# A change to a kernel

A Trainium2 kernel in raw Bass. Each change is traced through the code before it is run; then its result is given, and at the end why.

## The inputs

From the reference program:

~~~python
D_MODEL = 1024
BATCH = 1
SEQ = 512
DEPTH = 1
PLE_DIM = 256
M_HEADS = 4
M_HEAD_DIM = 128
M_WIDTH = M_HEADS * M_HEAD_DIM
M_CONV = 4
M_CHUNK = 64
DA_HEADS = 4
DA_HEAD_DIM = 64
DA_V_DIM = 2 * DA_HEAD_DIM
DA_QK_WIDTH = DA_HEADS * 2 * DA_HEAD_DIM
DA_WIDTH = DA_HEADS * DA_V_DIM
Q_BLOCK = 128
REL_BUCKETS = 32
REL_MAX_DIST = 128
D_FF = 2816
FFN_CONV = 3
N_BRANCHES = 2
EPS = 1e-6
NEG_BIG = -1e30
SPLITS = (M_WIDTH, M_WIDTH, M_WIDTH, M_WIDTH, M_HEADS, M_HEADS,
          DA_QK_WIDTH, DA_QK_WIDTH, DA_WIDTH, N_BRANCHES * D_MODEL)
IN_COLS = sum(SPLITS)
_first_inputs = first_inputs
DEPTH_2 = 2
N_MIXERS = 3
BLOCK = 128
NORM_EPS = 1e-6
SB_HEADS = 16
SB_HEAD_DIM = 64
SB_WIDTH = SB_HEADS * SB_HEAD_DIM
MLA_HEADS = 8
MLA_NOPE_DIM = 128
MLA_ROPE_DIM = 64
MLA_QK_DIM = MLA_NOPE_DIM + MLA_ROPE_DIM
MLA_V_DIM = 128
MLA_Q_RANK = 256
MLA_KV_RANK = 128
MLA_WIDTH = MLA_HEADS * MLA_V_DIM
ROPE_THETA = 10000.0
SWA_HEADS = 16
SWA_KV_HEADS = 4
SWA_HEAD_DIM = 64
H_A = 8
def setup_inputs(seed=0):
    out = dict(first_inputs(seed))
    for name, value in second_inputs(seed + 1).items():
        if name != "x":
            out[name + "_2"] = value
    for name, value in third_inputs(seed + 2).items():
        if name != "x":
            out[name + "_3"] = value
    return out
def setup_inputs(seed=0):
    import zlib
    import numpy as np
    out = dict(_drawn_inputs(seed))
    spreads = {}
    factors = {'m_conv_b': 7.518,
     'norm_ple_g': 8.0,
     'l0_norm_2': 8.0,
     'l1_norm_2': 8.0,
     'l1_q_a_norm_2': 8.0,
     'l1_kv_a_norm_2': 8.0,
     'l1_q_head_norm_2': 8.0,
     'l1_k_head_norm_2': 8.0,
     'norm_post_g_3': 23.424,
     'b_ada_3': 8.0,
     'norm_pre_g_3': 8.0,
     'sgu_ln_g_3': 6.527,
     'sgu_ln_b_3': 6.444,
     'sgu_b_3': 6.519,
     'fox_b_f_3': 3.939,
     'gnorm_a_g_3': 5.737,
     'gnorm_b_g_3': 5.94}
    for name, (base, spread) in spreads.items():
        noise = np.random.default_rng([zlib.crc32(name.encode()), seed]).standard_normal(out[name].shape)
        drawn = base * np.exp(spread * noise) if base else spread * noise
        out[name] = __import__('jax').numpy.asarray(drawn.astype(out[name].dtype))
    for name, factor in factors.items():
        out[name] = (out[name] * factor).astype(out[name].dtype)
    return out
~~~

## The kernel

This version passes the check below. Parts that the changes do not touch are left out, as marked.

~~~python
from contextlib import ExitStack
import numpy as np
import concourse.bass as bass
from concourse import mybir
F32 = mybir.dt.float32
F32R = mybir.dt.float32r
ALU = mybir.AluOpType
ACT = mybir.ActivationFunctionType
AX = mybir.AxisListType
P = 128
S = 512
D = 1024
DT = D // P
NQ = S // P
# ... lines 15 to 17 left out
CH = FT // 2
# ... lines 19 to 22 left out
SB_HEADS, SB_D = 16, 64
SB_PAIRS = SB_HEADS // 2
# ... lines 25 to 31 left out
BLK = [S - P * i for i in range(NQ)]
OFF = [0, 512, 896, 1152]
ZOFF = [0, 512, 1024, 896]
STRIPS = sum(BLK)
# ... lines 36 to 56 left out
G_SBV = G_PGATE + 4
G_SBG, G_SBQK, G_OUT2 = G_SBV + 4, G_SBV + 8, G_SBV + 16
# ... lines 59 to 66 left out
def build(nc, x_in, p_in, par_in, con_in, hot_in, rows_in, sguw_in, w_in, ada_in, rel_tmp, out, stage):
    with ExitStack() as ctx:
# ... lines 69 to 71 left out
        def sem(name):
            if name not in sems:
                sems[name] = ctx.enter_context(nc.semaphore(name))
            return sems[name]
        X = sb("X", [P, DT, S])
        HH = sb("HH", [P, DT, S], F32R)
        HL = sb("HL", [P, DT, S], F32R)
        YH = sb("YH", [P, DT, S], F32R)
        YL = sb("YL", [P, DT, S], F32R)
# ... lines 81 to 86 left out
        LBH = sb("LBH", [P, STRIPS], F32R)
        LBL = sb("LBL", [P, STRIPS], F32R)
# ... lines 89 to 91 left out
        PS = ctx.enter_context(nc.psum_tensor("PS", [P, 8, S], F32))
        PSF = PS[:, :, :].rearrange("p b n -> p (b n)")
# ... lines 94 to 101 left out
        class Carve:
# ... lines 103 to 109 left out
            def tiles(self, k, n=S):
                return self(k * n).rearrange("p (k n) -> p k n", k=k)
        a = Carve(ARENA_N - 9 * S)
        NT, NRS = a.tiles(8), a(S)
        a = Carve()
        VM, OG, QB, KB = a.tiles(NQ, M_W), a.tiles(4), a.tiles(2), a.tiles(2)
        AMB, ARG, CQ, HB = a(STRIPS), a(STRIPS), a.tiles(2), a.tiles(2)
# ... lines 117 to 119 left out
        VD, BT, QB_, KB_ = a.tiles(NQ, DA_W), a.tiles(4), a.tiles(2), a.tiles(2)
        SS, AJ, AT, HB_ = a.tiles(4), a.tiles(2), a.tiles(2), a.tiles(2)
        SQB_, RSB_, TB_, HOT = a(S), a(S), a(S), a(2 * NREL)
        a = Carve()
        GS, MIX, MT = a.tiles(4), a.tiles(8), a.tiles(2)
        a = Carve()
        CV, GE, GT = a.tiles(4), a.tiles(2), a.tiles(2)
        ada_at = a.at
        ADA = [a(2048) for _ in range(3)]
        PIN = a.tiles(2)
        ACC = ARENA[:, ada_at:ada_at + DT * S].rearrange("p (k n) -> p k n", k=DT)
        a = Carve()
        PPR, PSG = a.tiles(8), a.tiles(2)
        a = Carve()
        SV, SG, SQ_, SK_ = a.tiles(NQ, D), a.tiles(8), a.tiles(2), a.tiles(2)
        AZ, LB, ST = [a(STRIPS) for _ in range(2)], [a(STRIPS) for _ in range(2)], a(S)
        a = Carve()
        LV, LG, SQR = a.tiles(NQ, D), a.tiles(8), a.tiles(4)
        RAW = QKT0 = a.tiles(4)
        QKT = [QKT0, a.tiles(4)]
        RK, KBASE = a(S), a(S)
        PB, PT = a.tiles(2), a.tiles(2)
# ... lines 142 to 144 left out
        UG, VGT, FV = a.tiles(4), a.tiles(NQ, 512), a.tiles(NQ, 512)
        LNB, SGW, SGB = a.tiles(2), a(1024).rearrange("p (h i) -> p h i", h=8), a(512).rearrange("p (q i) -> p q i", q=4)
        YA, YB = a.tiles(4), a.tiles(4)
        FQ, FK = a.tiles(2), a.tiles(2)
        PB_, PT_ = a.tiles(2), a.tiles(2)
# ... lines 150 to 153 left out
        def psb(b, rows=slice(0, P)):
            return PS[rows, b, :]
# ... lines 156 to 207 left out
        def _(pool):
            def low(g, s):
                pool.wait_ge(sem("w_hi"), g + 1)
                nc.gpsimd.tensor_tensor(WL[s][:, :], WT[s][:, :], WH[s][:, :].bitcast(F32),
                                        ALU.subtract).then_inc(sem("w_lo"), 1)
# ... lines 213 to 219 left out
        def _(pe):
            n = dict(phase=0, sq=0, h=0, pending=False)
            tiles = [0]
# ... lines 223 to 226 left out
            def open_panel(g):
                pe.wait_ge(sem("w_lo"), g + 1)
                return g
            def take():
                t = tiles[0]
                tiles[0] += 1
                b = t % 2
                if t >= 2:
                    pe.wait_ge(sem(f"a_free{b}"), t // 2)
                return b
            def exact3(o, w, r, first, last):
                i0 = nc.tensor.matmul(o, w[0], r[0], start=first, stop=False, skip_group_check=True)
                nc.tensor.matmul(o, w[0], r[1], start=False, stop=False, skip_group_check=True)
                i2 = nc.tensor.matmul(o, w[1], r[0], start=False, stop=last, skip_group_check=True)
                return i0, i2
            def wtile(s, kt, ncol, k, c0, c1, base=0):
                w = lambda t: t[s][:, base + k * ncol + c0:base + k * ncol + c1]
                return w(WH), w(WL)
            def used(g, i0):
                if not (isinstance(g, int) and g == 0):
                    i0.then_inc(sem("w_used"), 1)
            def feature_tiles(g, s, kt, ncol, rh, rl, cols, base=0, first_of_panel=True, bank=None, done="a_done"):
                for j, c in enumerate(cols):
                    b = take() if bank is None else bank(j)
                    for k in range(kt):
                        if kt == DT:
                            h_tile(k)
                        i0, i2 = exact3(psb(b), wtile(s, kt, ncol, k, c, c + P, base), (rh(k), rl(k)), k == 0, k == kt - 1)
                        if first_of_panel and j == 0 and k == 0:
                            used(g, i0)
                    i2.then_inc(sem(done), 1)
            def token_tiles(g, s, kt, ncol, width, nt):
                per = S // width
                for t0 in range(0, NQ, per):
                    for c in range(0, ncol, width):
                        b = take()
                        for q in range(per):
                            tok = slice(P * (t0 + q), P * (t0 + q + 1))
                            for k in range(kt):
                                h_tile(k)
                                i0, i2 = exact3(PS[:, b, q * width:(q + 1) * width], (nt[0][:, k, tok], nt[1][:, k, tok]),
                                                wtile(s, kt, ncol, k, c, c + width), k == 0, k == kt - 1)
                                if t0 == 0 and c == 0 and q == 0 and k == 0:
                                    used(g, i0)
                        i2.then_inc(sem("a_done"), 1)
            h_hi, h_lo = (lambda k: HH[:, k, :]), (lambda k: HL[:, k, :])
# ... lines 273 to 290 left out
            def panel_h(g):
                open_panel(g)
                feature_tiles(g, g % 2, 8, 256, h_hi, h_lo, (0, P))
            def v_panel(g):
                open_panel(g)
                token_tiles(g, g % 2, 8, 256, 256, (HH, HL))
            def out_gemm(g0, ready=True):
                for g in range(g0, g0 + 4):
                    open_panel(g)
                    feature_tiles(g, g % 2, 8, 256, y_hi, y_lo, (0, P))
# ... lines 301 to 306 left out
            open_panel(G_IF)
            feature_tiles(G_IF, G_IF % 2, 8, P, h_hi, h_lo, (0,))
            for g in (G_VM, G_VM + 1):
                v_panel(g)
            for g in (G_OG, G_OG + 1):
                panel_h(g)
# ... lines 313 to 317 left out
            panel_h(G_MQK)
            pe.wait_ge(sem("u_ready"), 2)
            for h in range(M_HEADS):
# ... lines 321 to 329 left out
                for i in range(NQ + 1):
                    if i == 2:
                        if h < M_HEADS - 1:
                            panel_h(G_MQK + h + 1)
# ... lines 334 to 363 left out
            panel_h(G_DQK)
            pe.wait_ge(sem("relrow_ready"), 1)
            for h in range(DA_HEADS):
                pe.wait_ge(sem("dqk_ready"), 2 * (h + 1))
                for step in range(NQ + 2):
                    if step == 1:
                        if h < DA_HEADS - 1:
                            panel_h(G_DQK + h + 1)
# ... lines 372 to 408 left out
            for jp in range(4):
                for q in range(2):
                    panel_h(G_MERGE + 3 * jp + q)
                g = open_panel(G_MERGE + 3 * jp + 2)
                ym = lambda k, o=0: YH[:, k + o, :]
                for j in range(2):
                    for br in range(2):
                        feature_tiles(g, g % 2, 4, 256, lambda k: YH[:, 4 * br + k, :], lambda k: YL[:, 4 * br + k, :],
# ... lines 417 to 420 left out
            def ffn(g0, ada_on):
                t0 = tiles[0]
                def up(c, par_g):
                    for q in range(4):
                        g = g0 + (3 * c - 1 if not (isinstance(c, int) and c == 0) else 0) + q // 2
                        s = (par_g + q // 2) % 2
                        if q % 2 == 0:
                            open_panel(g)
# ... lines 429 to 432 left out
                        for k in range(8):
                            h_tile(k)
                            i0, i2 = exact3(psb(b), wtile(s, 8, 256, k, P * (q % 2), P * (q % 2) + P), (h_hi(k), h_lo(k)), k == 0, k == 7)
                            if q % 2 == 0 and k == 0:
                                used(g, i0)
                        i2.then_inc(sem("a_done"), 1)
                down0 = n.get("down", 0)
                b0 = (8 * CH + 4) * (down0 // CH)
                def down(c, s, last=False):
                    g = g0 + 3 * c + 4 - (2 if last else 0)
                    open_panel(g)
                    pe.wait_ge(sem("g_ready"), down0 + c + 1)
                    for j in range(8):
                        b = 4 + j % 4
                        pe.wait_ge(sem("b_read"), b0 + 8 * c + j + 1)
                        for k in range(2):
                            i0, i2 = exact3(psb(b), wtile(s, 2, D, k, P * j, P * j + P), (YH[:, k, :], YL[:, k, :]), k == 0, k == 1)
                            if j == 0 and k == 0:
                                used(g, i0)
                        i2.then_inc(sem("b_done"), 1)
# ... lines 453 to 476 left out
                tiles[0] = t0 + 4 * CH
# ... lines 478 to 482 left out
            open_panel(G_PLE)
            feature_tiles(G_PLE, G_PLE % 2, 2, D, lambda k: YH[:, 2 + k, :], lambda k: YL[:, 2 + k, :], [P * j for j in range(8)])
            norm()
            for g in range(G_PGATE, G_PGATE + 4):
                panel_h(g)
                if g > G_PGATE:
                    square(2 * (g - G_PGATE) - 2)
                    square(2 * (g - G_PGATE) - 1)
            norm(first=6, ready=False)
            if stage == 2:
                return
            norm()
            for g in range(G_SBV, G_SBV + 4):
                v_panel(g)
            for g in range(G_SBG, G_SBG + 4):
                panel_h(g)
            panel_h(G_SBQK)
            pe.wait_ge(sem("conr_ready"), 1)
            for p in range(SB_PAIRS):
                pe.wait_ge(sem("sqk_ready"), 2 * (p + 1))
                if p:
                    pe.wait_ge(sem("so_read"), 2 * p)
                for i in (0, 1, 3, 2):
                    for e in range(2):
                        b0, r = 2 + 3 * e, slice(64 * e, 64 * e + 64)
                        z = PSF[:, S * b0 + ZOFF[i]:S * b0 + ZOFF[i] + BLK[i]]
                        nc.tensor.matmul(z, SK_[r, p % 2, P * i:P * (i + 1)], SQ_[r, p % 2, P * i:S], start=i != 3, stop=False,
                                         skip_group_check=True)
                for e in range(2):
                    for i in range(NQ):
                        o = S * (2 + 3 * e) + ZOFF[i]
# ... lines 514 to 531 stand in the diff
                        w = 2 * p + e
                        m = nc.tensor.matmul(PS[64 * e:64 * e + 64, 2 + 3 * e, P * i:S], SV[:, i, 64 * w:64 * w + 64],
                                             AZ[e][:, ZOFF[i]:ZOFF[i] + BLK[i]], start=i == 0, stop=i == NQ - 1, skip_group_check=True)
                        if i == NQ - 1:
                            m.then_inc(sem("so_ready"), 1)
            pe.wait_ge(sem("sy_ready"), SB_PAIRS)
            end_phase()
            out_gemm(G_OUT2)
            if stage == 3:
                return
            def attention(w, score, pb, pt, vcols, out_ap, out_free, meanwhile=None):
                for step in range(NQ + 2):
                    if step == 2 and meanwhile:
                        meanwhile()
                    if step < NQ:
                        v = NQ * w + step
                        if v >= 2:
                            pe.wait_ge(sem("pe_exp"), n["att"] + v - 1)
                        score(step, PS[:, 2 + step % 2, 0:P * (step + 1)]).then_inc(sem("s_ready"), 1)
                    if 1 <= step <= NQ:
                        j = step - 1
                        v = NQ * w + j
                        pe.wait_ge(sem("pn_ready"), n["att"] + v + 1)
                        if v >= 2:
                            pe.wait_ge(sem("pt_ready"), n["att"] + v - 1)
                        for kb in range(j + 1):
                            m = nc.tensor.transpose(PS[:, 4 + j % 2, P * kb:P * (kb + 1)], pb[:, j % 2, P * kb:P * (kb + 1)], IDENT)
                        m.then_inc(sem("ptr_ready"), 1)
                    if step >= 2:
# ... lines 561 to 569 left out
            open_panel(G_LAT)
            feature_tiles(G_LAT, G_LAT % 2, 8, 256, h_hi, h_lo, (0, P))
            open_panel(G_LAT + 1)
            feature_tiles(G_LAT + 1, (G_LAT + 1) % 2, 8, 256, h_hi, h_lo, (0, P))
            for g in range(G_MLG, G_MLG + 4):
                panel_h(g)
            for k0, k1 in ((0, 2), (2, 3)):
                b = take()
# ... lines 578 to 580 left out
                m.then_inc(sem("a_done"), 1)
            pe.wait_ge(sem("lat_ready"), 1)
            open_panel(G_MLV)
            s = G_MLV % 2
            for t in range(NQ):
                for c in range(2):
                    b = take()
                    i0, i2 = exact3(psb(b), (HH[:, 2, P * t:P * (t + 1)], HL[:, 2, P * t:P * (t + 1)]),
                                    (WH[s][:, S * c:S * (c + 1)], WL[s][:, S * c:S * (c + 1)]), True, True)
                    if t == 0 and c == 0:
                        used(G_MLV, i0)
                    i2.then_inc(sem("a_done"), 1)
            def mla_head(h):
                g = open_panel(G_MLH + h)
                s = g % 2
                feature_tiles(g, s, 2, 256, h_hi, h_lo, (0, P))
                feature_tiles(g, s, 1, P, lambda k: HH[:, 2, :], lambda k: HL[:, 2, :], (0,), base=512, first_of_panel=False)
                pe.wait_ge(sem("hsq_ready"), 3 * (h + 1))
                b = take()
                nc.tensor.matmul(psb(b), ONES, SQR[:, 2, :], start=True, stop=False)
                nc.tensor.matmul(psb(b), ONES[0:64, :], SQR[0:64, 3, :], start=False, stop=True).then_inc(sem("a_done"), 1)
                b = take()
# ... lines 603 to 606 left out
                m.then_inc(sem("a_done"), 1)
# ... lines 608 to 632 left out
            for g in (G_U, G_U + 1):
                panel_h(g)
            for g in (G_VG, G_VG + 1, G_FV, G_FV + 1):
                v_panel(g)
            open_panel(G_FF)
            feature_tiles(G_FF, G_FF % 2, 8, P, h_hi, h_lo, (0,))
            pe.wait_ge(sem("ln_ready"), NQ)
            pe.wait_ge(sem("sgw_ready"), 1)
            for q in range(4):
                b = take()
# ... lines 643 to 647 left out
                m.then_inc(sem("a_done"), 1)
            panel_h(G_FQK)
            pe.wait_ge(sem("ncum_ready"), 1)
            for p in range(FOX_HEADS // 2):
                pe.wait_ge(sem("fqk_ready"), 2 * (p + 1))
                for e in range(2):
# ... lines 654 to 663 left out
                    attention(w, score, PB_, PT_, lambda kb: FV[:, kb, 64 * w:64 * w + 64],
                              lambda j: PS[64 * e:64 * e + 64, 6 + p % 2, P * j:P * (j + 1)], out_free,
                              meanwhile=(lambda: panel_h(G_FQK + p + 1)) if e == 0 and p < FOX_HEADS // 2 - 1 else None)
            for q in range(2):
                b = take()
# ... lines 669 to 671 left out
                m.then_inc(sem("a_done"), 1)
# ... lines 673 to 679 left out
        def _(act):
            n = dict(phase=0, nt=0, ms=0, att=0, x=0)
            tiles = [0]
# ... lines 683 to 686 left out
            def f(o, i, fn, **kw):
                return nc.scalar.activation(o, i, fn, **kw)
            def high(g, s):
# ... lines 690 to 692 left out
                nc.scalar.copy(WH[s][:, :], WT[s][:, :]).then_inc(sem("w_hi"), 1)
            def next_panel(g):
                if g + 1 < n_panels:
                    high(g + 1, (g + 1) % 2)
            def take():
                t = tiles[0]
                tiles[0] += 1
                act.wait_ge(sem("a_done"), t + 1)
                return t % 2
            def skip(k):
                tiles[0] += k
            def free(i, b):
                i.then_inc(sem(f"a_free{b}"), 1)
# ... lines 706 to 712 left out
            def norm(src=X, first=0, split=True, shift=None):
# ... lines 714 to 718 left out
                f(NRS, psb(3), ACT.Sqrt, scale=1.0 / D, bias=par("eps")).then_inc(sem("root_ready"), 1)
                if split:
                    for k in range(DT):
                        act.wait_ge(sem("nt_ready"), n["nt"] + k + 1)
                        if shift is None:
                            i = nc.scalar.copy(HH[:, k, :], NT[:, k, :])
# ... lines 725 to 728 left out
            def out_gemm(g0, src=X, **kw):
                for q in range(4):
                    next_panel(g0 + q)
# ... lines 732 to 735 left out
            def v_panel(g, dst, c0):
                next_panel(g)
                for q in range(2):
                    b = take()
                    free(nc.scalar.copy(dst[:, 2 * q:2 * q + 2, c0:c0 + 256], PS[:, b, :].rearrange("p (t n) -> p t n", t=2)), b)
            def gate_panel(g, dst, fn):
                next_panel(g)
                for q in range(2):
                    b = take()
                    free(f(dst[q], psb(b), fn), b)
# ... lines 746 to 750 left out
            next_panel(G_IF)
            skip(1)
            act.wait_ge(sem("az_ready"), 1)
            f(LROW[4][0:4, :], LROW[4][0:4, :], ACT.Exp, scale=-1.0)
# ... lines 755 to 761 left out
            nc.scalar.copy(COLS[:, 32:48], PS[:, 7, 0:16]).then_inc(sem("ucol_ready"), 1)
            next_panel(G_MQK)
# ... lines 764 to 768 left out
            def m_root():
                act.wait_ge(sem("mms"), n.setdefault("mms", 0) + 1)
                n["mms"] += 1
                f(RSB, psb(7), ACT.Sqrt, scale=1.0 / P, bias=par("eps")).then_inc(sem("mrs_ready"), 1)
            silus(0)
            for h in range(M_HEADS):
                act.wait_ge(sem("eg_mm"), h + 1)
                f(EGB, psb(7), ACT.Exp).then_inc(sem("eg_ready"), 1)
                for i in range(NQ):
                    act.wait_ge(sem("arg_ready"), NQ * h + i + 1)
                    f(ARG[:, OFF[i]:OFF[i] + BLK[i]], ARG[:, OFF[i]:OFF[i] + BLK[i]], ACT.Exp).then_inc(sem("dm_ready"), 1)
                if h < M_HEADS - 1:
                    next_panel(G_MQK + h + 1)
# ... lines 782 to 794 left out
            f(COLS[:, 25:27], COLS[:, 25:27], ACT.Exp).then_inc(sem("lame_ready"), 1)
# ... lines 796 to 799 left out
            def qk_copy(g, Q, K, w, name, scale=1.0):
                next_panel(g)
                for dst, sc in ((Q, scale), (K, 1.0)):
                    b = take()
                    f(dst[:, w % 2, :], psb(b), ACT.Copy, scale=sc).then_inc(sem(f"a_free{b}"), 1)
                act.drain().then_inc(sem(name), 2)
            def d_root():
# ... lines 807 to 809 left out
                f(RSB_, psb(7), ACT.Sqrt, scale=1.0 / (P * c), bias=par("eps_da")).then_inc(sem("drs_ready"), 1)
            def at_copy(v, j):
                act.wait_ge(sem("tr_ready"), v + 1)
                nc.scalar.copy(AT[:, j % 2, 0:P * (j + 1)], PS[:, 4 + j % 2, 0:P * (j + 1)]).then_inc(sem("at_ready"), 1)
            qk_copy(G_DQK, QB_, KB_, 0, "dqk_ready")
            for h in range(DA_HEADS):
                for step in range(NQ + 2):
                    if step == 1:
                        if h < DA_HEADS - 1:
                            qk_copy(G_DQK + h + 1, QB_, KB_, h + 1, "dqk_ready")
                        if h:
                            d_root()
                    if step < NQ:
                        j = step
                        for c in range(2):
# ... lines 825 to 827 left out
                            f(sl, sl, ACT.Exp, bias=COLS[:, 16 + u % 4:17 + u % 4],
# ... lines 829 to 837 left out
            for jp in range(4):
# ... lines 839 to 841 left out
                next_panel(G_MERGE + 3 * jp + 2)
# ... lines 843 to 846 left out
            def ffn(g0, conv):
                t0 = tiles[0]
                e0 = n.setdefault("ge", 0)
                v0 = n.setdefault("cv", 0)
                def mid(c):
                    for q in range(2):
# ... lines 853 to 855 left out
                        else:
                            act.wait_ge(sem("a_done"), t0 + 4 * c + q + 1)
                            b = (t0 + q) % 2
                            free(f(GE[:, q, :], psb(b), ACT.Silu), b)
                def hi(k, gk):
# ... lines 861 to 863 left out
                    nc.scalar.copy(WH[s][:, :], WT[s][:, :]).then_inc(sem("w_hi"), 1)
# ... lines 865 to 885 left out
                next_panel(g0 + 3 * CH - 1)
                tiles[0] = t0 + 4 * CH
                n["ge"] = e0 + 2 * CH
                if conv:
                    n["cv"] = v0 + 2 * CH
            f(COLS[:, 8:16], PAR[:, POFF["c"]:POFF["c"] + 8], ACT.Silu).then_inc(sem("c_ready"), 1)
            ffn(G_FFN1, True)
            if stage == 1:
                return
            next_panel(G_PLE)
            for j in range(8):
                b = take()
                free(nc.scalar.copy(PPR[:, j, :], psb(b)), b)
            norm()
            for q in range(4):
                next_panel(G_PGATE + q)
                for e in range(2):
                    k = 2 * q + e
                    b = take()
                    if k >= 2:
                        act.wait_ge(sem("pg_used"), k - 1)
                    f(PSG[:, e, :], psb(b), ACT.Sigmoid).then_inc(sem(f"a_free{b}"), 1)
                    act.drain().then_inc(sem("pg_ready"), 1)
                if q:
                    squares(X, 2 * q - 2, 2 * q)
            norm(first=6, split=False)
            if stage == 2:
                return
            norm()
            for q in range(4):
                v_panel(G_SBV + q, SV, 256 * q)
            for q in range(4):
# ... lines 918 to 938 stand in the diff
                return
            def attention(w, pb, pt, scale, meanwhile=None):
                for step in range(NQ + 2):
                    if step == 2 and meanwhile:
                        meanwhile()
                    if step < NQ:
                        v = n["att"] + NQ * w + step
                        act.wait_ge(sem("nm_ready"), v + 1)
                        if NQ * w + step >= 2:
                            act.wait_ge(sem("ptr_ready"), v - 1)
                        f(pb[:, step % 2, 0:P * (step + 1)], PS[:, 2 + step % 2, 0:P * (step + 1)], ACT.Exp, scale=scale(step),
                          bias=COLS[:, 16 + step:17 + step], accum_out=COLS[:, step:step + 1]).then_inc(sem("pe_exp"), 1)
                    if step >= 2:
                        j = step - 2
                        act.wait_ge(sem("ptr_ready"), n["att"] + NQ * w + j + 1)
                        nc.scalar.copy(pt[:, j % 2, 0:P * (j + 1)], PS[:, 4 + j % 2, 0:P * (j + 1)]).then_inc(sem("pt_ready"), 1)
            for q in range(2):
                next_panel(G_LAT + q)
                for e in range(2):
                    b = take()
                    k = 2 * q + e
                    f(SQR[:, k, :], psb(b), ACT.Square)
                    free(nc.scalar.copy(RAW[:, k, :] if k < 3 else KBASE, psb(b)), b)
            act.drain().then_inc(sem("lsq_ready"), 1)
            for q in range(4):
                gate_panel(G_MLG + q, [LG[:, 2 * q, :], LG[:, 2 * q + 1, :]], ACT.Silu)
            b = take()
            free(f(RQ, psb(b), ACT.Sqrt, scale=1.0 / Q_RANK, bias=par("eps")), b)
            b = take()
            free(f(RK, psb(b), ACT.Sqrt, scale=1.0 / KV_RANK, bias=par("eps")), b)
            act.drain().then_inc(sem("lroot_ready"), 1)
            next_panel(G_MLV)
            for t in range(NQ):
                for c in range(2):
                    b = take()
                    free(nc.scalar.copy(LV[:, t, S * c:S * (c + 1)], psb(b)), b)
            def mla_head(h):
                next_panel(G_MLH + h)
                if h == 0:
                    act.wait_ge(sem("lat_ready"), 1)
                for k in range(3):
                    b = take()
                    i = f(SQR[:, k, :], psb(b), ACT.Square)
                    i.then_inc(sem("hsq_ready"), 1)
                    if k != 1:
                        free(f(QKT[h % 2][:, k, :], psb(b), ACT.Copy, scale=par("qn_g" if k == 0 else "kn_g")), b)
                b = take()
                free(f(RK, psb(b), ACT.Sqrt, scale=1.0 / MLA_QK, bias=par("eps")), b)
                b = take()
                free(f(COLS[:, 48 + 4 * (h % 2):52 + 4 * (h % 2)], PS[:, b, 0:4], ACT.Sqrt, scale=1.0 / MLA_QK, bias=par("eps")), b)
# ... lines 989 to 1006 left out
            for q in range(2):
                next_panel(G_VG + q)
                for e in range(2):
                    b = take()
                    free(f(VGT[:, 2 * e:2 * e + 2, 256 * q:256 * q + 256], PS[:, b, :].rearrange("p (t n) -> p t n", t=2),
# ... lines 1012 to 1015 left out
            next_panel(G_FF)
            skip(1)
            act.wait_ge(sem("fz_ready"), 1)
            f(NCUM[0:8, :], NCUM[0:8, :], ACT.Exp, scale=-1.0)
# ... lines 1020 to 1024 left out
            qk_copy(G_FQK, FQ, FK, 0, "fqk_ready")
            for p in range(FOX_HEADS // 2):
                for e in range(2):
                    attention(2 * p + e, PB_, PT_, lambda j: FOX_D ** -0.5,
                              (lambda: qk_copy(G_FQK + p + 1, FQ, FK, p + 1, "fqk_ready")) if e == 0 and p < FOX_HEADS // 2 - 1 else None)
# ... lines 1030 to 1033 left out
            for q in range(2):
                b = take()
                free(f(FQ[:, q, :], psb(b), ACT.Sqrt, scale=1.0 / 512, bias=par("eps")), b)
# ... lines 1037 to 1043 left out
        def _(dve):
            n = dict(phase=0, root=0, hh=0, att=0)
            tiles = [0]
            ts, tt, stt = nc.vector.tensor_scalar, nc.vector.tensor_tensor, nc.vector.scalar_tensor_tensor
# ... lines 1048 to 1051 left out
            def take():
                t = tiles[0]
                tiles[0] += 1
                dve.wait_ge(sem("a_done"), t + 1)
                return t % 2
            def skip(k):
                tiles[0] += k
            def free(i, b):
                i.then_inc(sem(f"a_free{b}"), 1)
# ... lines 1061 to 1065 left out
            def norm(gain, shift=None):
                root()
                for k in range(DT + 1):
                    if k < DT:
                        stt(out=NT[:, k, :], in0=X[:, k, :], scalar=gain(k), in1=NRS, op0=ALU.mult, op1=ALU.mult).then_inc(sem("nt_ready"), 1)
                    if k:
                        dve.wait_ge(sem("hh_ready"), n["hh"] + k)
                        hh = HH[:, k - 1, :].bitcast(F32)
                        if shift is None:
                            i = tt(HL[:, k - 1, :], NT[:, k - 1, :], hh, ALU.subtract)
                        else:
                            i = stt(out=HL[:, k - 1, :], in0=NT[:, k - 1, :], scalar=shift(k - 1), in1=hh, op0=ALU.add, op1=ALU.subtract)
# ... lines 1078 to 1081 left out
            def split(src, k, done=None):
                nc.vector.tensor_copy(YH[:, k, :], src)
                dve.drain()
                i = tt(YL[:, k, :], src, YH[:, k, :].bitcast(F32), ALU.subtract)
                if done:
                    i.then_inc(sem(done), 1)
            def add_out(dst, first=False):
                for k in range(8):
                    b = take()
                    if first:
                        free(nc.vector.tensor_copy(dst[:, k, :], psb(b)), b)
                    else:
                        free(tt(dst[:, k, :], psb(b), dst[:, k, :], ALU.add), b)
                    new()
            def conv(dst, b, taps, bias, w):
                ts(dst, psb(b), w(taps - 1), bias, ALU.mult, ALU.add)
                for d in range(1, taps):
                    dve.drain()
                    i = stt(out=dst[:, d:S], in0=PS[:, b, 0:S - d], scalar=w(taps - 1 - d), in1=dst[:, d:S], op0=ALU.mult, op1=ALU.add)
                return i
            def log_sigmoid_begin(z, az, name):
                stt(out=az, in0=z, scalar=-1.0, in1=z, op0=ALU.mult, op1=ALU.max).then_inc(sem(name), 1)
# ... lines 1104 to 1107 left out
            b = take()
            nc.vector.tensor_copy(z, PS[32:36, b, :])
            free(ts(li, PS[0:4, b, :], par("b_i", 0, slice(0, 4)), None, ALU.add), b)
            dve.drain()
            ts(z, z, par("b_f", 0, slice(0, 4)), None, ALU.add)
            dve.drain()
            log_sigmoid_begin(z, az, "az_ready")
            ts(z, z, 0.0, None, ALU.min)
# ... lines 1116 to 1118 left out
            tt(z, z, az, ALU.subtract)
# ... lines 1120 to 1123 left out
            tt(u, li, cum, ALU.subtract).then_inc(sem("u_ready"), 1)
# ... lines 1125 to 1129 left out
            ts(nm, li, -1.0, None, ALU.mult)
            dve.drain()
            tt(negm, nm, cum, ALU.subtract)
            dve.drain().then_inc(sem("u_ready"), 1)
            skip(4 + 4)
            def m_conv(h):
                for q in range(2):
                    b = take()
# ... lines 1138 to 1141 left out
                    free(i, b)
                    dve.drain().then_inc(sem("mcv_ready"), 1)
            def m_finish(h):
# ... lines 1145 to 1147 left out
                stt(out=TB, in0=HB[:, h % 2, :], scalar=par("m_norm", h), in1=RSB, op0=ALU.mult, op1=ALU.mult)
# ... lines 1149 to 1155 left out
            for h in range(M_HEADS):
                dve.wait_ge(sem("mb_ready"), h + 1)
                for i in range(NQ):
                    ts(ARG[:, OFF[i]:OFF[i] + BLK[i]], PS[:, 2, P * i:S], COLS[:, 32 + 4 * i + h:33 + 4 * i + h], 0.0,
                       ALU.add, ALU.min).then_inc(sem("arg_ready"), 1)
                for i in range(NQ):
# ... lines 1162 to 1166 left out
                    stt(out=AMB[:, o:o + BLK[i]], in0=PS[:, 3 + i % 2, 0:BLK[i]], scalar=float(P) ** -0.5, in1=ARG[:, o:o + BLK[i]],
# ... lines 1168 to 1174 left out
                stt(out=EGB, in0=psb(6), scalar=-1.0, in1=EGB, op0=ALU.mult, op1=ALU.max)
# ... lines 1176 to 1195 left out
            tt(COLS[:, 24:25], COLS[:, 26:27], COLS[:, 25:26], ALU.subtract)
            dve.drain()
            ts(COLS[:, 24:25], COLS[:, 24:25], -LAM_INIT, None, ALU.add)
            skip(4 + 8)
            dve.wait_ge(sem("bt_dma"), 16)
            def d_finish(h):
# ... lines 1202 to 1204 left out
                stt(out=TB_, in0=HB_[:, h % 2, :], scalar=par("da_norm", h), in1=RSB_, op0=ALU.mult, op1=ALU.mult)
# ... lines 1206 to 1208 left out
            for h in range(DA_HEADS):
                for step in range(NQ + 1):
                    if step < NQ:
                        j = step
                        w = P * (j + 1)
                        for c in range(2):
# ... lines 1215 to 1217 left out
                            stt(out=SS[:, u % 4, 0:w], in0=PS[:, 2 + c, 0:w], scalar=DA_D ** -0.5, in1=bias,
# ... lines 1219 to 1222 left out
                            ts(COLS[:, 16 + u % 4:17 + u % 4], COLS[:, 20 + u % 4:21 + u % 4], -1.0, None, ALU.mult).then_inc(sem("dnm_ready"), 1)
                    if step:
# ... lines 1225 to 1236 left out
                        ts(AJ[:, j % 2, 0:w], SS[:, u % 4, 0:w], r0, None, ALU.mult)
                        dve.drain()
                        stt(out=AJ[:, j % 2, 0:w], in0=SS[:, (u + 1) % 4, 0:w], scalar=r1, in1=AJ[:, j % 2, 0:w],
# ... lines 1240 to 1251 left out
            for jp in range(4):
                skip(4)
                dve.wait_ge(sem("gs_ready"), jp + 1)
                for j in range(2):
                    dst = MIX[:, 2 * jp + j, :]
                    b = take()
                    free(tt(dst, psb(b), GS[:, 2 * j, :], ALU.mult), b)
                    b = take()
                    free(tt(MT[:, j, :], psb(b), GS[:, 2 * j + 1, :], ALU.mult), b)
# ... lines 1261 to 1267 left out
            for k in range(8):
                i = tt(YL[:, k, :], MIX[:, k, :], YH[:, k, :].bitcast(F32), ALU.subtract)
# ... lines 1270 to 1272 left out
            def ffn(gain, shift, conv_on, dst):
                norm(gain, shift)
                t0 = tiles[0]
# ... lines 1276 to 1279 left out
                def up(c):
                    if conv_on:
                        for q in range(4):
                            b = (t0 + q) % 2
                            dve.wait_ge(sem("a_done"), t0 + 4 * c + q + 1)
                            k = 2 * c + (q if q < 2 else FT + q - 2)
                            i = conv(CV[:, q, :], b, 3, par("fconv_b", k), lambda j: par("fconv_w", 2 * FT * j + k))
                            free(i, b)
                            if q >= 2:
                                dve.drain().then_inc(sem("cv_ready"), 1)
                    else:
                        dve.drain()
                        for q in range(2):
                            dve.wait_ge(sem("a_done"), t0 + 4 * c + 2 + q + 1)
                            b = (t0 + q) % 2
                            free(tt(GT[:, q, :], psb(b), GE[:, q, :], ALU.mult), b)
                def product(c):
# ... lines 1297 to 1304 left out
                    for q in range(2):
                        i = tt(YL[:, q, :], GT[:, q, :], YH[:, q, :].bitcast(F32), ALU.subtract)
# ... lines 1307 to 1321 left out
                if conv_on:
# ... lines 1323 to 1326 left out
                    for k in range(2):
                        i = tt(YL[:, 2 + k, :], PIN[:, k, :], YH[:, 2 + k, :].bitcast(F32), ALU.subtract)
                    i.then_inc(sem("p_ready"), 1)
                down(CH - 1, last=True)
                tiles[0] = t0 + 4 * CH
                n["down"] = down0 + CH
            ffn(lambda k: par("norm_ffn", k), None, True, X)
            dve.wait_ge(sem("ada_used"), NADA)
            tt(MOD[:, :], PS[:, 2, 0:72], PAR[:, POFF["b_ada"]:POFF["b_ada"] + 72], ALU.add)
            dve.drain()
            for s in range(3):
                sc, gt = MOD[:, 24 * s + 8:24 * s + 16], MOD[:, 24 * s + 16:24 * s + 24]
                stt(out=sc, in0=sc, scalar=1.0, in1=PAR[:, POFF["pre"] + 8 * s:POFF["pre"] + 8 * s + 8], op0=ALU.add, op1=ALU.mult)
                stt(out=gt, in0=gt, scalar=1.0, in1=PAR[:, POFF["post"] + 8 * s:POFF["post"] + 8 * s + 8], op0=ALU.add, op1=ALU.mult)
            dve.drain()
            for s in (0, 2):
                gt = MOD[:, 24 * s + 16:24 * s + 24]
                ts(gt, gt, 0.5, None, ALU.mult)
            if stage == 1:
                dve.drain().then_inc(sem("x_final"), 1)
                return
            norm(lambda k: par("norm_ple", k))
            skip(8 + 8)
            for k in range(8):
                dve.wait_ge(sem("pg_ready"), k + 1)
                tt(PSG[:, k % 2, :], PSG[:, k % 2, :], PPR[:, k, :], ALU.mult)
                dve.drain()
                tt(X[:, k, :], X[:, k, :], PSG[:, k % 2, :], ALU.add).then_inc(sem("pg_used"), 1)
                new()
            root()
            for k in range(DT):
                stt(out=X[:, k, :], in0=X[:, k, :], scalar=par("norm_final", k), in1=NRS, op0=ALU.mult, op1=ALU.mult)
                new()
            if stage == 2:
                dve.drain().then_inc(sem("x_final"), 1)
                return
# ... lines 1363 to 1383 stand in the diff
                    w = 2 * p + e
                    r = slice(64 * e, 64 * e + 64)
                    dve.wait_ge(sem("so_ready"), w + 1)
                    tt(ST[r, :], PS[r, 2 + 3 * e, :], SG[r, p, :], ALU.mult).then_inc(sem("so_read"), 1)
                dve.drain()
                split(ST, p, "sy_ready")
                dve.drain()
            end_phase()
            add_out(X)
            if stage == 3:
                dve.drain().then_inc(sem("x_final"), 1)
                return
            def attention(w, pb, scale, meanwhile=None):
                for step in range(NQ + 1):
                    if step == 2 and meanwhile:
                        meanwhile()
                    if step < NQ:
                        v = n["att"] + NQ * w + step
                        dve.wait_ge(sem("s_ready"), v + 1)
                        nc.vector.tensor_reduce(COLS[:, 20 + step:21 + step], PS[:, 2 + step % 2, 0:P * (step + 1)], AX.X, ALU.max)
                        dve.drain()
                        ts(COLS[:, 16 + step:17 + step], COLS[:, 20 + step:21 + step], scale(step), -1.0, ALU.mult, ALU.mult)\
                            .then_inc(sem("nm_ready"), 1)
                    if step:
                        j = step - 1
                        v = n["att"] + NQ * w + j
                        dve.wait_ge(sem("pe_exp"), v + 1)
                        nc.vector.reciprocal(COLS[:, 4 + j:5 + j], COLS[:, j:j + 1])
                        dve.drain()
                        ts(pb[:, j % 2, 0:P * (j + 1)], pb[:, j % 2, 0:P * (j + 1)], COLS[:, 4 + j:5 + j], None, ALU.mult).then_inc(sem("pn_ready"), 1)
            norm(lambda k: par("l1_norm", k))
            skip(4 + 8 + 2 + 8)
            dve.wait_ge(sem("a_done"), tiles[0] - 10)
# ... lines 1417 to 1420 left out
            for k in range(3):
                g = par("q_a", k) if k < 2 else par("kv_a")
                stt(out=RAW[:, k, :], in0=RAW[:, k, :], scalar=g, in1=RQ if k < 2 else RK, op0=ALU.mult, op1=ALU.mult)
# ... lines 1424 to 1427 left out
            for k in range(3):
                i = tt(HL[:, k, :], RAW[:, k, :], HH[:, k, :].bitcast(F32), ALU.subtract)
            TRIG = con("trig")
            stt(out=KBASE, in0=KBASE, scalar=par("kr_g"), in1=TRIG, op0=ALU.mult, op1=ALU.mult)
# ... lines 1432 to 1438 left out
            def mla_head(h):
                QK = QKT[h % 2]
                skip(1)
                b = take()
                dve.wait_ge(sem("hsq_ready"), 3 * h + 2)
                free(stt(out=QK[:, 1, :], in0=psb(b), scalar=par("qr_g"), in1=TRIG, op0=ALU.mult, op1=ALU.mult), b)
# ... lines 1445 to 1449 left out
                ts(COLS[:, 56 + 4 * (h % 2):60 + 4 * (h % 2)], COLS[:, 56 + 4 * (h % 2):60 + 4 * (h % 2)], MLA_QK ** -0.5, None, ALU.mult)
# ... lines 1451 to 1471 left out
            def post(s):
                root()
                for k in range(DT + 1):
                    if k < DT:
                        stt(out=NT[:, k, :], in0=ACC[:, k, :], scalar=mod(s, 2)(k), in1=NRS, op0=ALU.mult, op1=ALU.mult)
# ... lines 1477 to 1496 left out
            b = take()
            z = YB[0:8, 1, :]
            free(ts(z, PS[0:8, b, :], par("fox_bf", 0, slice(0, 8)), None, ALU.add), b)
            dve.drain()
            log_sigmoid_begin(z, NCUM[0:8, :], "fz_ready")
            ts(z, z, 0.0, None, ALU.min)
# ... lines 1503 to 1505 left out
            tt(z, z, NCUM[0:8, :], ALU.subtract)
# ... lines 1507 to 1509 left out
            ts(NCUM[0:8, :], NCUM[0:8, :], -float(FOX_D) ** 0.5, None, ALU.mult)
# ... lines 1511 to 1514 left out
            for t in range(NQ):
                ts(VGT[:, t, :], VGT[:, t, :], STAT[:, 24 + 2 * t:25 + 2 * t], STAT[:, 44 + t:45 + t], ALU.subtract, ALU.mult)
# ... lines 1517 to 1522 left out
            for q in range(4):
                b = take()
                bias = SGB[:, q, :].unsqueeze(1).to_broadcast([P, NQ, P])
                free(tt(YA[:, q, :].rearrange("p (t i) -> p t i", t=NQ), PS[:, b, :].rearrange("p (t i) -> p t i", t=NQ), bias, ALU.add), b)
# ... lines 1527 to 1542 left out
            for q, (src, g) in enumerate(((YA, "gn_a"), (YB, "gn_b"))):
                for k in range(4):
                    stt(out=src[:, k, :], in0=src[:, k, :], scalar=par(g, k), in1=FQ[:, q, :], op0=ALU.mult, op1=ALU.mult)
# ... lines 1546 to 1549 left out
            for k in range(8):
                i = tt(YL[:, k, :], (YA if k < 4 else YB)[:, k % 4, :], YH[:, k, :].bitcast(F32), ALU.subtract)
# ... lines 1552 to 1577 left out
def weight_stream(a):
    out = []
    w = a["w_in"]
    q0, k0, v0, o0, i0, f0, dq, dk, dv, ga = np.cumsum([0, 512, 512, 512, 512, 4, 4, 512, 512, 512])
    out += list(pack(w, [cols((i0, i0 + 4), (-1, 28), (f0, f0 + 4), (-1, 92))]))
# ... lines 1583 to 1599 left out
    out += list(pack(w, [cols((P * p, P * p + P), (D + P * p, D + P * p + P)) for p in range(SB_PAIRS)]))
# ... lines 1601 to 1705 left out
~~~

## The check

Each version is built for the chip and then run in the instruction-level simulator with its race detector on. The run must end, and the outputs must be finite and agree with the reference within bounds. A version can fail by a data race, a semaphore race, a deadlock, NaN or inf, wrong values, a read of memory that it has not written, or a refusal by the build. The simulator fills memory that was never written with NaN and refuses most reads of bytes that still belong to an earlier tile.

## Change 1, to the kernel above

~~~diff
--- before.py
+++ after.py
@@ -514,18 +514,28 @@
                         m = nc.tensor.matmul(PSF[:, o:o + P], IDENT_R, NOTS_R, start=False, stop=False, skip_group_check=True)
                     m.then_inc(sem("z_ready"), 1)
                 if p < SB_PAIRS - 1:
-                    panel_h(G_SBQK + p + 1)
+                    g = open_panel(G_SBQK + p + 1)
+                    feature_tiles(g, g % 2, 8, 256, h_hi, h_lo, (0,))
+                    bk = take()
+                    for k in range(5):
+                        exact3(psb(bk), wtile(g % 2, 8, 256, k, P, 2 * P), (h_hi(k), h_lo(k)), k == 0, False)
                 for e in range(2):
                     w = 2 * p + e
                     b0 = 2 + 3 * e
-                    pe.wait_ge(sem("sl_ready"), w + 1)
-                    for i in range(NQ):
-                        for j in range(i, NQ):
-                            o = S * b0 + ZOFF[i] + P * (j - i)
-                            for part in (LBH, LBL):
+                    pe.wait_ge(sem("slh_ready"), w + 1)
+                    for part, name in ((LBH, "sfh_ready"), (LBL, "sf_ready")):
+                        if part is LBL:
+                            pe.wait_ge(sem("sl_ready"), w + 1)
+                        for i in range(NQ):
+                            for j in range(i, NQ):
+                                o = S * b0 + ZOFF[i] + P * (j - i)
                                 m = nc.tensor.matmul(PSF[:, o:o + BLK[j]], TRI_R if j == i else ONES_R, part[:, ZOFF[j]:ZOFF[j] + BLK[j]],
                                                      start=False, stop=j == NQ - 1 and part is LBL, skip_group_check=True)
-                    m.then_inc(sem("sf_ready"), 1)
+                        m.then_inc(sem(name), 1)
+                if p < SB_PAIRS - 1:
+                    for k in range(5, 8):
+                        i0, i2 = exact3(psb(bk), wtile(g % 2, 8, 256, k, P, 2 * P), (h_hi(k), h_lo(k)), False, k == 7)
+                    i2.then_inc(sem("a_done"), 1)
                 pe.wait_ge(sem("sa_ready"), 2 * p + 2)
                 for i in range(NQ):
                     for e in range(2):
@@ -918,21 +928,32 @@
                 gate_panel(G_SBG + q, [SG[:, 2 * q, :], SG[:, 2 * q + 1, :]], ACT.Silu)
             qk_copy(G_SBQK, SQ_, SK_, 0, "sqk_ready", scale=SB_D ** -0.5)
             for p in range(SB_PAIRS):
-                for e in range(2):
-                    act.wait_ge(sem("z_ready"), 2 * p + e + 1)
-                    f(AZ[e], PSF[:, S * (2 + 3 * e):S * (2 + 3 * e) + STRIPS], ACT.Abs).then_inc(sem("saz_ready"), 1)
+                act.wait_ge(sem("z_ready"), 2 * p + 1)
+                f(AZ[0], PSF[:, S * 2:S * 2 + STRIPS], ACT.Abs).then_inc(sem("sabs_ready"), 1)
                 act.drain()
-                for e in range(2):
-                    f(AZ[e], AZ[e], ACT.Exp, scale=-1.0)
+                f(AZ[0], AZ[0], ACT.Exp, scale=-1.0)
+                act.wait_ge(sem("saz_ready"), p + 1)
+                f(AZ[1], AZ[1], ACT.Exp, scale=-1.0)
                 act.drain()
                 for e in range(2):
                     f(AZ[e], AZ[e], ACT.Ln, bias=1.0).then_inc(sem("sln_ready"), 1)
+                for e in range(2):
+                    w = 2 * p + e
+                    act.wait_ge(sem("slb_ready"), w + 1)
+                    if w:
+                        act.wait_ge(sem("sfh_ready"), w)
+                    nc.scalar.copy(LBH[:, :], LB[e]).then_inc(sem("slh_ready"), 1)
                 if p < SB_PAIRS - 1:
-                    qk_copy(G_SBQK + p + 1, SQ_, SK_, p + 1, "sqk_ready", scale=SB_D ** -0.5)
+                    next_panel(G_SBQK + p + 1)
+                    free(f(SQ_[:, (p + 1) % 2, :], psb(take()), ACT.Copy, scale=SB_D ** -0.5), tiles[0] % 2 ^ 1)
                 for e in range(2):
                     act.wait_ge(sem("sf_ready"), 2 * p + e + 1)
                     b0 = 2 + 3 * e
                     f(AZ[e], PSF[:, S * b0:S * b0 + STRIPS], ACT.Exp).then_inc(sem("sa_ready"), 1)
+                if p < SB_PAIRS - 1:
+                    b = take()
+                    free(nc.scalar.copy(SK_[:, (p + 1) % 2, :], psb(b)), b)
+                    act.drain().then_inc(sem("sqk_ready"), 2)
             end_phase()
             out_gemm(G_OUT2)
             if stage == 3:
@@ -1363,21 +1384,22 @@
             norm(lambda k: par("l0_norm", k))
             skip(8 + 8 + 2 * SB_PAIRS)
             for p in range(SB_PAIRS):
+                dve.wait_ge(sem("z_ready"), 2 * p + 2)
+                zp = PSF[:, S * 5:S * 5 + STRIPS]
+                ts(LB[1], zp, -1.0, 0.0, ALU.mult, ALU.min)
+                dve.drain()
+                stt(AZ[1], LB[1], -2.0, zp, ALU.mult, ALU.subtract).then_inc(sem("saz_ready"), 1)
+                dve.wait_ge(sem("sabs_ready"), p + 1)
+                ts(LB[0], PSF[:, S * 2:S * 2 + STRIPS], -1.0, 0.0, ALU.mult, ALU.min)
+                for e in range(2):
+                    dve.wait_ge(sem("sln_ready"), 2 * p + e + 1)
+                    dve.drain()
+                    tt(LB[e], LB[e], AZ[e], ALU.subtract).then_inc(sem("slb_ready"), 1)
                 for e in range(2):
                     w = 2 * p + e
-                    b0 = 2 + 3 * e
-                    zp = PSF[:, S * b0:S * b0 + STRIPS]
-                    dve.wait_ge(sem("saz_ready"), w + 1)
-                    ts(LB[e], zp, -1.0, 0.0, ALU.mult, ALU.min)
-                for e in range(2):
-                    w = 2 * p + e
-                    dve.wait_ge(sem("sln_ready"), w + 1)
-                    dve.drain()
-                    tt(LB[e], LB[e], AZ[e], ALU.subtract)
+                    dve.wait_ge(sem("slh_ready"), w + 1)
                     if w:
                         dve.wait_ge(sem("sf_ready"), w)
-                    dve.drain()
-                    nc.vector.tensor_copy(LBH[:, :], LB[e])
                     dve.drain()
                     tt(LBL[:, :], LB[e], LBH[:, :].bitcast(F32), ALU.subtract).then_inc(sem("sl_ready"), 1)
                 for e in range(2):
~~~

### Trace

1. Hunks in diff order.
 - PE, projection: `panel_h` for the next pair becomes one feature tile, then `bk = take()` with k = 0..4. Banks 0/1, `w_used`, `a_done`.
 - PE, suffix sums: one `sl_ready` wait becomes `slh_ready` for the LBH part and `sl_ready` for the LBL part. New `sfh_ready` after LBH, `sf_ready` after LBL. Banks 2-4 or 5-7.
 - PE: k = 5..7 of the split tile run after both heads, then `a_done`.
 - ACT: Abs stays for AZ[0] only (`sabs_ready`). AZ[1] comes from DVE (`saz_ready`). The LBH copy moves to ACT (`slb_ready`, `sfh_ready`, `slh_ready`). `qk_copy` is split into Q before and K after the exponentials.
 - DVE: makes LB[1] and AZ[1] from banks 5-7, then LB[0], then LB minus AZ (`slb_ready`), then LBL after `slh_ready` and `sf_ready`.

2. Split tile: can its accumulation be broken? `take()` gives banks 0/1 only, and everything issued between k = 4 and k = 5 writes banks 2 to 7. The Trainium skill's PSUM page says a `first_mm` clears bits only in its own bank and quadrants, so the partial sum keeps its bits. The first `exact3` has start at k == 0 and the last has stop at k == 7. All eight k are covered: 0..4 and 5..7.

3. Weight slot of the split tile: is WH[g % 2] replaced before k = 5..7? `next_panel(g)` on ACT does `high(g + 1, (g + 1) % 2)`, the other slot. Slot g % 2 is next rewritten by high(g + 2), called from `next_panel(g + 1)` in the following pair, after ACT's take for this K tile, whose `a_done` follows k = 7. Closed by that take. `used(g, i0)` still fires once, in `feature_tiles`.

4. Tile counts. For p = 0 PE takes two tiles, as `panel_h` did. ACT takes one before the exponentials and one after. DVE still skips 8 + 8 + 2 * 8. In `free(f(..., psb(take()), ...), tiles[0] % 2 ^ 1)` the first argument is evaluated first, so tiles[0] = t + 1 and (t + 1) % 2 ^ 1 = t % 2, the right bank. The pair's `sqk_ready` rises by 2 at a drain after both copies, matching the PE wait for 2(p + 1).

5. Can the K tile deadlock? ACT reaches the K take after `sf_ready` 2p + 1 and 2p + 2. PE posts both before k = 5..7, and posts the K tile's `a_done` before waiting for `sa_ready`. ACT's Q take needs only the first feature tile, issued before PE waits for `slh_ready`. No cycle appears.

6. PSUM banks with two readers. ACT's Abs reads banks 2-4 after `z_ready` 2p + 1, while PE may still write banks 5-7. DVE waits for `z_ready` 2p + 2 and reads banks 5-7, so ACT and DVE are on different banks. DVE then waits for `sabs_ready` p + 1 before it reads banks 2-4, and ACT has left PSUM by then. PE writes banks 2-4 again after `slh_ready` 2p + 1, which follows `slb_ready` 2p + 1, whose instruction follows a drain after the LB[0] read. Banks 5-7 were read earlier on DVE, also before a drain. Closed.

7. AZ[1] value: LB[1] = min(-z, 0), so -2·LB - z = 2·max(z, 0) - z = |z|. For a large negative masked score the result is the magnitude, finite, and exp(-|z|) is 0. A drain separates the two DVE instructions. The stt has one PSUM input, zp, and the other in SBUF, which is legal. Who still reads AZ[1] from pair p - 1? PE's output matmuls; DVE waited for `so_ready` 2p at the end of that pair. Closed.

8. LB and AZ chain: ACT waits for `saz_ready` p + 1 before the Exp on AZ[1], drains, and Ln posts `sln_ready` twice. DVE waits 2p + 1 and 2p + 2, with drains before each subtract. `slb_ready` rises twice per pair, from DVE only. LB[0] is rewritten next pair on DVE after the earlier `so_ready` waits, which follow ACT's copies and DVE's own subtracts.

9. LBH, one buffer for both heads. Its writer is `nc.scalar.copy(LBH[:, :], LB[e])`. Its readers are PE's LBH matmuls and DVE's `tt(LBL[:, :], LB[e], LBH[:, :].bitcast(F32), ALU.subtract)`. Question: for w = 1, does the ACT copy wait for both readers of w = 0?
 - ACT, w = 0: waits `slb_ready` 1, writes LBH, posts `slh_ready` 1.
 - PE: `slh_ready` 1 passes, ten LBH matmuls, posts `sfh_ready` 1, then waits `sl_ready` 1.
 - DVE: `slh_ready` 1 passes, drain, reads LBH for LBL, posts `sl_ready` 1.
 - ACT, w = 1: waits `slb_ready` 2 and `sfh_ready` 1, writes LBH.
 `slb_ready` 2 is posted in the DVE loop before the LBL loop, so it says nothing about the LBL subtract. `sfh_ready` 1 is posted by PE before its `sl_ready` 1 wait, so it says nothing about it either. No wait on `sl_ready` exists on ACT. The DVE read of LBH for head 0 and the ACT write for head 1 are unordered.

10. Does something indirect order them? The removed DVE copy into LBH sat on the same engine as the subtract, with drains between, and that ordering left with it. ACT between the two copies executes nothing else. In a middle pair, p = 3: w = 7 waits `slb_ready` 8 and `sfh_ready` 7, the same gap. The even case w = 6 waits `slb_ready` 7, posted by DVE after pair 2's subtracts and drains, so it is ordered. The last pair, w = 15, repeats the odd gap. The hole thus exists eight times.

11. Would the spans be near each other? PE's LBH pass streams 512 + 2·384 + 3·256 + 4·128 = 2560 columns; the DVE subtract covers 1280 fp32 elements at one per cycle at 0.96 GHz, about 1.3 µs plus fixed cost. Both start from `slh_ready`. At full PE rate the pass is about 1.1 µs, so a real overlap is plausible, though the absence of an ordering does not depend on it.

12. LBL: DVE rewrites it for w after `sf_ready` w, which follows PE's LBL part of w - 1. Closed. PE reading LBH for w after `slh_ready` w + 1 is closed too.

13. Weighing: the split tile, bank sharing, counts and values hold. The unordered ACT write against the DVE read of LBH is met in the first pair and on every odd head. The forecast is a data race on LBH, reported before any comparison of values; wrong LBL residues would be its milder consequence.

Verdict before the run: it fails with a data race (chance of passing: 4 in 100).

### Result

The version failed with a data race.

~~~text
RaceCondition: Single-core race (core 0)
WRITE(LBH) without proper synchronization with prior op READ(LBH) which is DVE instruction #764, but this WRITE is only synchronized with DVE instructions through #763.
Prior Instruction I-12626 : DVE TensorTensor out=[dt.float32r@LBL_set:[[1280, 128], [1, 1280]]] in=[dt.float32@ARENA_set+12800:[[17472, 128], [1, 1280]], dt.float32@LBH_set:[[1280, 128], [1, 1280]]] op=AluOpType.subtract  update:S[sl_ready]++1
Current Instruction I-10008 : ACT TensorCopy wait:S[sfh_ready]>=1 out=[dt.float32r@LBH_set:[[1280, 128], [1, 1280]]] in=[dt.float32@ARENA_set+14080:[[17472, 128], [1, 1280]]]  update:S[slh_ready]++1
~~~

## Trying a fix

Step 9 found it: the prior op is the DVE subtract that reads LBH and posts `sl_ready`; the current one is the ACT copy for w = 1, waiting for `sfh_ready` 1. ACT must also wait for `sl_ready` w, beside `sfh_ready`, which still covers PE's reads.

~~~diff
--- before.py
+++ after.py
@@ -943,4 +943,5 @@
                     if w:
                         act.wait_ge(sem("sfh_ready"), w)
+                        act.wait_ge(sem("sl_ready"), w)
                     nc.scalar.copy(LBH[:, :], LB[e]).then_inc(sem("slh_ready"), 1)
                 if p < SB_PAIRS - 1:
~~~

`sl_ready` w is the completion of the LBL subtract of head w - 1, so both readers of LBH precede the next copy. No cycle arises: that subtract needs only `slh_ready` w and `sf_ready` w - 1, both reachable earlier. The next `sl_ready` increment follows `slh_ready` w + 1 and hence this wait. LBL, AZ, LB and the banks recheck as ordered. The remaining risk is a second fault in left-out lines, which seems small. Chance of passing: 91 in 100.

The patched version passed the check.

The run confirms that one added wait suffices in the simulator; the patched version was not run on a chip. It cures the fault. Given up is the overlap of head 1's LBH copy with head 0's LBL subtract; at even w the order already existed. "needs only" leaves out earlier waits in DVE's queue, which earlier posts satisfy. By the printed waits, waiting for `sf_ready` w instead would also order both readers, but it would hold the copy behind the LBL matmuls of head w - 1 too, which do not read LBH.

## Why change 1 failed

The deciding rule is in the Trainium skill's architecture page: engines run in parallel and synchronize only through semaphores. Before the change the LBH copy and the subtract were both on DVE, with `dve.drain()` between, so the next copy followed the last read. A chip is exposed too: LBL could be formed from head 1's high part. Whether the two spans overlap in time was not run.

The trace in hindsight. The forecast of a data race on LBH was right. Steps 9 and 10 decided it and hold, and the message bears out the pair at w = 1. The odd heads 1, 3, ..., 15 make eight places. Step 11's timing takes full PE rate for these operands, which no run shows, and the verdict did not need it. Step 3's "in the following pair" does not hold for p = 6, where `next_panel(g + 1)` is called from ACT's `out_gemm(G_OUT2)`; that call also follows the K tile's take, so the closure stands. The pass of the patched version agrees with the closures of the split tile, bank sharing and counts in steps 2 to 8, in the simulator only.

To carry over. When the write of a shared single buffer moves to another engine, list every reader of the previous contents and check that the new writer's waits order it after each reader's last read, whether by that reader's own count or through a chain of other waits, as `slb_ready` did at even w. Here PE's `sfh_ready` covered one reader and the subtract that had shared DVE with the old writer was left out.
